# A change to a kernel

A Trainium2 kernel in Tile. Each change is traced through the code before it is run; then its result is given, and at the end why.

## The inputs

From the reference program:

~~~python
D_MODEL = 1024
BATCH = 1
SEQ = 2048
DEPTH = 1
GRID_W = 64
MIX_WIDTH = 2 * D_MODEL
HG_WIDTH = MIX_WIDTH // 2
HG_HEAD_DIM = 128
HG_HEADS = HG_WIDTH // HG_HEAD_DIM
HG_CHUNK = 32
NA_WIDTH = MIX_WIDTH - HG_WIDTH
NA_HEAD_DIM = 64
NA_HEADS = NA_WIDTH // NA_HEAD_DIM
NA_ROWS_MAX = 8
NA_KC = 16
NA_SPAN = 2 * NA_KC
IN_COLS = 5 * HG_WIDTH + 4 * NA_WIDTH
ADA_COLS = 3 * D_MODEL
DEEPNORM_ALPHA = (2 * DEPTH) ** 0.25
DEEPNORM_BETA = (8 * DEPTH) ** -0.25
LN_EPS = 1e-5
RMS_EPS = 1e-6
kernel_name = "hymba_hgrn2_natten_deepnorm_encoder"
_drawn_inputs = setup_inputs
def setup_inputs(seed: int = 0) -> dict:
    key = jax.random.key(seed)
    ks = jax.random.split(key, 12)
    f32 = jnp.float32
    x = jax.random.normal(ks[0], (BATCH, SEQ, D_MODEL), f32)
    c = jax.random.normal(ks[1], (BATCH, D_MODEL), f32)
    ada_w = jax.random.normal(ks[2], (DEPTH, D_MODEL, ADA_COLS), f32) * D_MODEL ** -0.5
    ada_b = jax.random.normal(ks[3], (DEPTH, ADA_COLS), f32) * 0.02
    w_in = jax.random.normal(ks[4], (DEPTH, D_MODEL, IN_COLS), f32) * D_MODEL ** -0.5
    lb_logits = jax.random.normal(ks[5], (2, DEPTH, HG_WIDTH), f32)
    hg_norm_g = 1.0 + 0.02 * jax.random.normal(ks[6], (DEPTH, HG_HEAD_DIM), f32)
    rpb = jax.random.normal(ks[7], (DEPTH, NA_HEADS, 2 * NA_ROWS_MAX - 1, 2 * NA_KC - 1), f32) * 0.1
    w_out = jax.random.normal(ks[8], (DEPTH, MIX_WIDTH, D_MODEL), f32) * (MIX_WIDTH ** -0.5 * DEEPNORM_BETA)
    ln_g = 1.0 + 0.02 * jax.random.normal(ks[9], (DEPTH, D_MODEL), f32)
    ln_b = 0.02 * jax.random.normal(ks[10], (DEPTH, D_MODEL), f32)
    return {"x": x, "c": c, "ada_w": ada_w, "ada_b": ada_b, "w_in": w_in, "lb_logits": lb_logits,
            "hg_norm_g": hg_norm_g, "rpb": rpb, "w_out": w_out, "ln_g": ln_g, "ln_b": ln_b}
def setup_inputs(seed=0):
    import zlib
    import numpy as np
    out = dict(_drawn_inputs(seed))
    spreads = {}
    factors = {'ada_b': 4.584, 'hg_norm_g': 68.912, 'rpb': 62.222, 'ln_g': 22.032, 'ln_b': 23.242}
    for name, (base, spread) in spreads.items():
        noise = np.random.default_rng([zlib.crc32(name.encode()), seed]).standard_normal(out[name].shape)
        drawn = base * np.exp(spread * noise) if base else spread * noise
        out[name] = __import__('jax').numpy.asarray(drawn.astype(out[name].dtype))
    for name, factor in factors.items():
        out[name] = (out[name] * factor).astype(out[name].dtype)
    return out
~~~

## The kernel

This version passes the check below.

~~~python
import math
from contextlib import ExitStack, contextmanager
import concourse.bass as bass
import concourse.tile as tile
from concourse import mybir
from concourse.masks import make_identity
from concourse._compat import with_exitstack
F32 = mybir.dt.float32
F32R = mybir.dt.float32r
U32 = mybir.dt.uint32
AF = mybir.ActivationFunctionType
ALU = mybir.AluOpType
PSUM = bass.MemoryType.PSUM
D = 1024
SEQ = 2048
P = 128
KT = D // P
HALF = 1024
GRP = 512
NHEAD = 8
NPAIR = 8
GW = 64
BIG = -1.0e30
ECAP = 1.0e18
ALPHA = 2.0 ** 0.25
LN_EPS = 1e-5
PRI = 1500
RMS_EPS = 1e-6
KS = (0, 8, 24, 32)
@with_exitstack
def body(ctx: ExitStack, tc: tile.TileContext, t):
    nc = tc.nc
    dve, act, pool, pe = nc.vector, nc.scalar, nc.gpsimd, nc.tensor
    dma = nc.sync.dma_start
    x, out = t["x"], t["out"]
    cp = ctx.enter_context(tc.tile_pool(name="cp", bufs=1))
    pp = ctx.enter_context(tc.tile_pool(name="pp", bufs=2, space=PSUM))
    main = ctx.enter_context(ExitStack())
    hp = main.enter_context(tc.tile_pool(name="hp", bufs=1))
    wp = main.enter_context(tc.tile_pool(name="wp", bufs=2))
    sh = main.enter_context(tc.tile_pool(name="sh", bufs=2))
    cur = {}
    @contextmanager
    def psum_phase(name, psb, pmap={}):
        with tc.tile_pool(name="p" + name, bufs=1, space=PSUM, reuse_waits="tile") as q:
            cur.update(psum=q, ps=psb, map=pmap)
            yield
    @contextmanager
    def phase(name, bufs, smap={}):
        with tc.tile_pool(name=name, bufs=1, reuse_waits="tile") as p:
            cur.update(pool=p, bufs=bufs, smap=smap, lo=pool if name[0] == "h" else dve)
            yield
    def dram(name, shape, dt=F32):
        if name in t:
            return t[name]
        return nc.dram_tensor(name, shape, dt, kind="Internal").ap()
    yq = [dram(f"yq{i}", (P, 4, SEQ)) for i in range(4)]
    yT = [yq[i // 4][:, i % 4, :] for i in range(16)]
    gate_d = dram("gate_d", (8, P))
    hs = [dram(f"hs{k}", (P, 2, HALF)) for k in range(KT)]
    op_d = [dram(f"op{i}", (P, HALF)) for i in range(NHEAD)]
    qb_d = [dram(f"qb{i}", (P, HALF)) for i in range(NHEAD)]
    sg_d = [dram(f"sgd{i}", (P, HALF)) for i in range(NHEAD)]
    nq_d = [dram(f"nq{i}", (P, 512)) for i in range(NPAIR)]
    nk_d = [dram(f"nk{i}", (P, 768)) for i in range(NPAIR)]
    nv_d = [dram(f"nv{i}", (P, 768)) for i in range(NPAIR)]
    ng_d = [dram(f"ng{i}", (P, 512)) for i in range(NPAIR)]
    tedge = dram("tedge", (NPAIR, 3, 16, 15, 2, 32))
    tint = dram("tint", (NPAIR, 3, 16, 22, 2, 32))
    cnt = [0]
    def nm(s):
        cnt[0] += 1
        return f"{s}_{cnt[0]}"
    def tl(tag, dt=F32, shape=None):
        if tag in cur["smap"]:
            tag = cur["smap"][tag]
            return sh.tile([P, 512], dt, tag=tag, name=nm(tag), bufs=SH[tag])
        return cur["pool"].tile([P, 512] if shape is None else shape, dt, tag=tag, name=nm(tag), bufs=cur["bufs"].get(tag, 1))
    def short(dt=F32):
        return tl("s", dt)
    def ps(tag="mx"):
        if tag == "pj":
            return pp.tile([P, 512], F32, tag=tag, name=nm("pj"))
        tag = cur["map"].get(tag, tag)
        return cur["psum"].tile([P, 512], F32, tag=tag, name=nm("ps"), bufs=cur["ps"][tag])
    act.preload_act_table_set("natural_log_exp_and_others")
    ident = cp.tile([P, P], F32, name="ident")
    make_identity(nc, ident)
    ones = cp.tile([P, P], F32R, name="ones")
    pool.memset(ones.bitcast(F32), 1.0)
    eps_ln = cp.tile([P, 1], F32, name="eps_ln")
    pool.memset(eps_ln, LN_EPS)
    eps_rms = cp.tile([P, 1], F32, name="eps_rms")
    pool.memset(eps_rms, RMS_EPS)
    adab = cp.tile([P, 24], F32, name="adab")
    dma(adab, t["ada_b"])
    shift = cp.tile([P, KT], F32, name="shift")
    scale1 = cp.tile([P, KT], F32, name="scale1")
    gatec = cp.tile([P, KT], F32, name="gatec")
    mod = {}
    def mod_init():
        c = mod["c"] = tl("cb", shape=[P, D])
        dma(c, t["c"].to_broadcast([P, D]))
        r = tl("ada", shape=[P, D])
        act.activation(r, c, AF.Exp, scale=-1.0)
        sigmoid(r)
        dve.tensor_mul(c, c, r)
    def modcol(j, dst, plus):
        w = tl("ada", shape=[P, D])
        dma(w, t["ada_w"][j])
        s = cp.tile([P, 1], F32, tag="mods", name=nm("mods"), bufs=4)
        if plus and j < 8 + MODP:
            pool.tensor_tensor(w, w, mod["c"], op=ALU.mult)
            act.activation(w, w, AF.Copy, accum_out=s)
        else:
            dve.tensor_tensor_reduce(w, w, mod["c"], scale=1.0, scalar=0.0, op0=ALU.mult, op1=ALU.add, accum_out=s)
        dve.scalar_tensor_tensor(dst, s, plus, adab[:, j:j + 1], op0=ALU.add, op1=ALU.add)
    def modgate():
        for m in range(8):
            modcol(16 + m, gatec[:, m:m + 1], 0.0)
        dma(gate_d.rearrange("m p -> p m"), gatec)
    def rstd_of(dst, var, epst, scale, newton=True):
        n = dst.shape[1]
        v = cp.tile([P, n], F32, tag="rs_v", name=nm("v"), bufs=4)
        dve.tensor_scalar(v, var, scale, epst, op0=ALU.mult, op1=ALU.add)
        l = cp.tile([P, n], F32, tag="rs_l", name=nm("l"), bufs=4)
        act.activation(l, v, AF.Ln)
        act.activation(dst, l, AF.Exp, scale=-0.5)
        dve.tensor_mul(l, dst, dst)
        dve.tensor_mul(l, l, v)
        dve.tensor_scalar(l, l, -0.5, 1.5, op0=ALU.mult, op1=ALU.add)
        dve.tensor_mul(dst, dst, l)
    def ln_tile(src, dst, on_act=0):
        st = cp.tile([P, 2, 6], F32, tag="bnst", name=nm("bnst"), bufs=4)
        for i in range(2):
            dve.bn_stats(st[:, i, :], src[i])
        mv = cp.tile([P, 2], F32, tag="bnmv", name=nm("bnmv"), bufs=4)
        dve.bn_aggr(mv, st)
        r = cp.tile([P, 1], F32, tag="bnr", name=nm("bnr"), bufs=4)
        rstd_of(r, mv[:, 1:2], LN_EPS, 1.0)
        if on_act:
            b = cp.tile([P, 1], F32, tag="bnr", name=nm("bnr"), bufs=4)
            dve.scalar_tensor_tensor(b, mv[:, 0:1], -1.0, r, op0=ALU.mult, op1=ALU.mult)
        for i in range(2):
            if i < on_act:
                act.activation(dst[i], src[i], AF.Identity, scale=r, bias=b)
            else:
                dve.tensor_scalar(dst[i], src[i], mv[:, 0:1], r, op0=ALU.subtract, op1=ALU.mult)
    def xhat_tiles(g):
        xs = []
        for i in range(4):
            xt = [tl("x"), tl("x")]
            r0 = g * GRP + i * P
            for a in range(2):
                dma(xt[a], x[r0:r0 + P, a * 512:(a + 1) * 512])
            ln_tile(xt, xt, ONACT)
            xs.append(xt)
        return xs
    def h_piece(xs, k, hi, lo, e_lo):
        pt = ps("pt")
        for i in range(4):
            pe.transpose(pt[:, i * P:(i + 1) * P], xs[i][k // 4][:, (k % 4) * P:(k % 4 + 1) * P], ident)
        tmp = short()
        act.activation(tmp, pt, AF.Identity, scale=scale1[:, k:k + 1], bias=shift[:, k:k + 1])
        dve.tensor_copy(hi, tmp)
        e_lo.tensor_tensor(lo, tmp, hi, op=ALU.subtract)
    hts = {}
    RL = 1
    ONACT = 2
    MODP = 4
    def h_alloc():
        for g in range(2):
            for k in range(KT):
                for s in range(2):
                    hts[g, k, s] = hp.tile([P, GRP], F32R, tag=f"h{g}_{k}_{s}", name=nm("h"))
    def load_split(src, nb, alloc=None, pri=PRI):
        his, los = [], []
        with tc.high_priority(offset=pri):
            for i in range(nb):
                raw = wp.tile([P, 512], F32, tag="wraw", name=nm("wr"))
                dma(raw, src(i))
                if alloc:
                    hi, lo = alloc("wh"), alloc("wl")
                else:
                    hi = wp.tile([P, 512], F32R, tag="whi", name=nm("wh"), bufs=3)
                    lo = wp.tile([P, 512], F32R, tag="wlo", name=nm("wl"), bufs=3)
                act.activation(hi, raw, AF.Copy)
                (cur["lo"] if not alloc or i else pool).tensor_tensor(lo, raw, hi, op=ALU.subtract)
                his.append(hi)
                los.append(lo)
        return his, los
    def proj_mm(pz, his, los, g, k):
        wh = his[k // 4][:, (k % 4) * P:(k % 4 + 1) * P]
        wl = los[k // 4][:, (k % 4) * P:(k % 4 + 1) * P]
        for n, (a, b) in enumerate(((wh, hts[g, k, 0]), (wh, hts[g, k, 1]), (wl, hts[g, k, 0]))):
            pe.matmul(pz, a, b, start=(k == 0 and n == 0), stop=(k == KT - 1 and n == 2))
    def proj(ct):
        wv = t["w_in"][ct]
        his, los = load_split(lambda i: wv[:, i * 512:(i + 1) * 512], 2)
        for g in range(2):
            pz = ps("pj")
            for k in range(KT):
                proj_mm(pz, his, los, g, k)
            yield pz
    lbt = cp.tile([P, 16], F32, name="lbt")
    l1m = cp.tile([P, 16], F32, name="l1m")
    def lower_bounds():
        lg = cp.tile([P, 16], F32, name="lbl")
        dma(lg, t["lb_logits"])
        dve.tensor_tensor(lbt, lg, lg, op=ALU.subtract)
        act.activation(lbt, lbt, AF.Exp)
        dve.reciprocal(lg, lbt)
        dve.tensor_mul(lbt, lbt, lg)
        dve.tensor_tensor(lbt, lbt, lbt, op=ALU.subtract)
        dve.tensor_scalar(l1m, lbt, -1.0, 1.0, op0=ALU.mult, op1=ALU.add)
        act.activation(l1m, l1m, AF.Ln)
    normg = cp.tile([P, 1], F32, name="normg")
    dma(normg, t["hg_norm_g"])
    sfb, pdb, pd_i, msk = [], [], [0], {}
    def hgrn_init():
        p = cur["pool"]
        for n, shape in (("mska", [P, P]), ("mskd", [P, 2, 32]), ("msks", [P, 32])):
            msk[n] = p.tile(shape, F32, tag=n, name=n)
            dma(msk[n], t[n])
        for i in range(2):
            b = p.tile([P, 2 * P], F32, tag=f"pdb{i}", name=f"pdb{i}")
            pool.memset(b, 0.0)
            pdb.append(b)
        for u in range(NHEAD):
            sfb.append(p.tile([P, P], F32, tag=f"sfb{u}", name=f"sfb{u}"))
    def sigmoid(e):
        dve.tensor_scalar_min(e, e, ECAP)
        act.activation(e, e, AF.Ln, bias=1.0)
        act.activation(e, e, AF.Exp, scale=-1.0)
    def rms_out(u, g, o_sb, sg, tok):
        sq = tl("t")
        act.activation(sq, o_sb, AF.Square)
        pss = ps("ss")
        sh_ = tl("rh", F32R)
        dve.tensor_copy(sh_, sq)
        pe.matmul(pss, ones, sh_, start=True, stop=False)
        sl_ = tl("rl", F32R)
        (pool if RL else dve).tensor_tensor(sl_, sq, sh_, op=ALU.subtract)
        pe.matmul(pss, ones, sl_, start=False, stop=True)
        r = tl("t")
        act.activation(r, pss, AF.Ln, scale=1.0 / 128.0, bias=eps_rms)
        act.activation(r, r, AF.Exp, scale=-0.5)
        dve.tensor_mul(r, r, o_sb)
        yv = tl("t")
        pool.tensor_tensor(yv, r, sg, op=ALU.mult)
        dma(yT[u][:, tok:tok + 512], yv)
    def v4(tl, b):
        return tl.rearrange("p (n c) -> p n c", c=b)
    def hgrn_proj(u, half):
        st = {"e": {}, "q": [], "vt": [], "sg": []}
        for d, c0 in ((0, 2048), (1, 3072)):
            pz = list(proj((c0 + u * P) // P))
            with tc.high_priority(offset=PRI):
                for g in range(2):
                    e = tl("e")
                    act.activation(e, pz[g], AF.Exp, scale=-1.0)
                    st["e"][d, g] = e
        pq = list(proj(u))
        with tc.high_priority(offset=PRI):
            for g in range(2):
                q = tl("q")
                dve.tensor_copy(q, pq[g])
                st["q"].append(q)
        pi = list(proj((1024 + u * P) // P))
        with tc.high_priority(offset=PRI):
            for g in range(2):
                v = tl("vt")
                act.activation(v, pi[g], AF.Copy)
                st["vt"].append(v)
        pg = list(proj((4096 + u * P) // P))
        for g in range(2):
            with tc.high_priority(offset=PRI):
                gt = tl("gt")
                act.activation(gt, pg[g], AF.Copy, scale=normg[:, 0:1])
                r = tl("gt")
                act.activation(r, pg[g], AF.Exp, scale=-1.0)
            sigmoid(r)
            sg = tl("sg")
            pool.tensor_tensor(sg, gt, r, op=ALU.mult)
            st["sg"].append(sg)
        return st
    def hgrn(u, half, st):
        zs, qs, vts, sgs = st["e"], st["q"], st["vt"], st["sg"]
        S = {}
        if half == 1:
            S[0, 0] = sfb[u]
        ubs, decs, qibs, os_, vs = {}, {}, {}, {}, {}
        decb_all = tl("decb", shape=[P, 8])
        for g in range(2):
            q, vt = qs[g], vts[g]
            pv = ps("tr")
            for b in range(4):
                pe.transpose(pv[:, b * P:(b + 1) * P], vt[:, b * P:(b + 1) * P], ident)
            v = tl("v")
            act.activation(v, pv, AF.Copy)
            cs, ks = {}, {}
            for d in range(2):
                col = d * 8 + u
                e = zs[d, g]
                dve.tensor_scalar_min(e, e, ECAP)
                L = tl("g")
                act.activation(L, e, AF.Ln, bias=1.0)
                c = tl("c")
                act.activation(c, e, AF.Ln, scale=lbt[:, col:col + 1], bias=1.0)
                r = tl("g")
                act.activation(r, L, AF.Exp, scale=-1.0, bias=l1m[:, col:col + 1])
                k = e
                pool.tensor_tensor(k, e, r, op=ALU.mult)
                for b in range(4):
                    lo, hi = b * P, (b + 1) * P
                    if d == 0:
                        sl = slice(lo, hi)
                    else:
                        sl = slice(hi - 1, lo - 1 if lo else None, -1)
                    dve.tensor_tensor_scan(c[:, sl], c[:, sl], L[:, sl], 0.0, op0=ALU.add, op1=ALU.subtract)
                cs[d], ks[d] = c, k
            us = {}
            for d in range(2):
                c, k = cs[d], ks[d]
                last = 127 if d == 0 else 0
                ei = tl("ei")
                act.activation(ei, c, AF.Exp)
                dec = tl("dec", shape=[P, 4])
                dve.tensor_copy(dec, v4(ei, P)[:, :, last])
                decs[d, g] = dec
                if d == 1:
                    dve.tensor_copy(decb_all[:, g * 4:g * 4 + 4], v4(ei, P)[:, :, last])
                qi = tl(f"qi{d}")
                dve.tensor_mul(qi, q, ei)
                qibs[d, g] = qi
                de = tl("de")
                pool.tensor_tensor(v4(de, P), v4(c, P)[:, :, last:last + 1].to_broadcast([P, 4, P]), v4(c, P), op=ALU.subtract)
                act.activation(de, de, AF.Exp)
                dve.tensor_mul(de, k, de)
                pk = ps("tr")
                for b in range(4):
                    pe.transpose(pk[:, b * P:(b + 1) * P], de[:, b * P:(b + 1) * P], ident)
                ke = tl("ke")
                act.activation(ke, pk, AF.Copy)
                pu = ps("pu")
                for b in range(4):
                    pe.matmul(pu[:, b * P:(b + 1) * P], ke[:, b * P:(b + 1) * P], v[:, b * P:(b + 1) * P], start=True, stop=True)
                if d == 0:
                    for b in range(4):
                        bb = g * 4 + b
                        if half == 0 and bb == 7:
                            sn = sfb[u]
                        else:
                            sn = tl("Sf", shape=[P, P])
                        if (0, bb) in S:
                            dve.scalar_tensor_tensor(sn, S[0, bb], dec[:, b:b + 1], pu[:, b * P:(b + 1) * P], op0=ALU.mult, op1=ALU.add)
                        else:
                            dve.tensor_copy(sn, pu[:, b * P:(b + 1) * P])
                        S[0, bb + 1] = sn
                else:
                    if g == 0:
                        ub = tl("ub")
                        act.activation(ub, pu, AF.Copy)
                        ubs[g] = ub
                    else:
                        ubs[g] = pu
            pb = ps("pb")
            pa = ps("pa")
            for d in range(2):
                c, k = cs[d], ks[d]
                mid = 7 if d == 0 else 8
                d0 = tl("d0")
                dve.tensor_tensor(v4(d0, 16), v4(c, 16), v4(c, 16)[:, :, mid:mid + 1].to_broadcast([P, 32, 16]), op=ALU.subtract)
                eq = tl("d0")
                act.activation(eq, d0, AF.Exp)
                act.activation(d0, d0, AF.Exp, scale=-1.0)
                dve.tensor_mul(eq, eq, q)
                pool.tensor_tensor(d0, d0, k, op=ALU.mult)
                for b in range(4):
                    for j in range(4):
                        o0 = b * P + j * 32
                        dst = pb[j * 32:(j + 1) * 32, d * P + b * 32:d * P + (b + 1) * 32]
                        pe.matmul(dst, d0[:, o0:o0 + 32], eq[:, o0:o0 + 32], start=True, stop=True, skip_group_check=True, tile_position=(0, j * 32))
            for w in (16, 32, 64):
                n2 = 512 // (2 * w)
                xq, xk = tl("x"), tl("x")
                cv = {d: cs[d].rearrange("p (n s c) -> p n s c", s=2, c=w) for d in range(2)}
                kv = {d: ks[d].rearrange("p (n s c) -> p n s c", s=2, c=w) for d in range(2)}
                xqv = xq.rearrange("p (n s c) -> p n s c", s=2, c=w)
                xkv = xk.rearrange("p (n s c) -> p n s c", s=2, c=w)
                rf = cv[0][:, :, 0, w - 1:w].to_broadcast([P, n2, w])
                rb = cv[1][:, :, 1, 0:1].to_broadcast([P, n2, w])
                dve.tensor_tensor(xkv[:, :, 0, :], rf, cv[0][:, :, 0, :], op=ALU.subtract)
                dve.tensor_tensor(xqv[:, :, 1, :], cv[0][:, :, 1, :], rf, op=ALU.subtract)
                pool.tensor_tensor(xkv[:, :, 1, :], rb, cv[1][:, :, 1, :], op=ALU.subtract)
                pool.tensor_tensor(xqv[:, :, 0, :], cv[1][:, :, 0, :], rb, op=ALU.subtract)
                act.activation(xk, xk, AF.Exp)
                act.activation(xq, xq, AF.Exp)
                dve.tensor_mul(xkv[:, :, 0, :], xkv[:, :, 0, :], kv[0][:, :, 0, :])
                dve.tensor_mul(xkv[:, :, 1, :], xkv[:, :, 1, :], kv[1][:, :, 1, :])
                dve.tensor_mul(xq, xq, q)
                for b in range(4):
                    m = max(w, 32)
                    for j in range(P // m):
                        s0 = j * m
                        t0 = s0 if w == 16 else (j ^ 1) * m
                        pe.matmul(pa[s0:s0 + m, b * P + t0:b * P + t0 + m], xk[:, b * P + s0:b * P + s0 + m],
                                  xq[:, b * P + t0:b * P + t0 + m], start=True, stop=True, skip_group_check=True, tile_position=(0, s0))
            pm = tl("pm")
            dve.copy_predicated(v4(pm, P), msk["mska"].rearrange("p (o c) -> p o c", o=1).to_broadcast([P, 4, P]).bitcast(U32), v4(pa, P))
            pd = pdb[pd_i[0] % 2]
            pd_i[0] += 1
            for d in range(2):
                dve.copy_predicated(v4(pd[:, d * P:(d + 1) * P], 32), msk["mskd"][:, d:d + 1, :].to_broadcast([P, 4, 32]).bitcast(U32), v4(pb[:, d * P:(d + 1) * P], 32))
            ps_ = tl("pd", shape=[P, P])
            dve.tensor_tensor(ps_, pd[:, 0:P], pd[:, P:2 * P], op=ALU.add)
            for j in range(4):
                sl = slice(j * 32, (j + 1) * 32)
                dve.copy_predicated(v4(pm, P)[sl, :, sl], msk["msks"][sl].rearrange("p (o c) -> p o c", o=1).to_broadcast([32, 4, 32]).bitcast(U32), v4(ps_, 32)[sl])
            po = ps("po")
            for b in range(4):
                sl = slice(b * P, (b + 1) * P)
                bb = g * 4 + b
                has_f = (0, bb) in S
                has_b = not (g == 1 and b == 3)
                pe.matmul(po[:, sl], v[:, sl], pm[:, sl], start=(b == 0), stop=not (has_f or has_b), skip_group_check=True)
                if has_f:
                    pe.matmul(po[:, sl], S[0, bb], qibs[0, g][:, sl], start=False, stop=not has_b, skip_group_check=True)
            os_[g] = po
        R = None
        if half == 0:
            ds_ = tl("dsuf", shape=[P, 8])
            pool.memset(ds_[:, 7:8], 1.0)
            for b in range(6, -1, -1):
                dve.tensor_mul(ds_[:, b:b + 1], ds_[:, b + 1:b + 2], decb_all[:, b + 1:b + 2])
        for g in (1, 0):
            po = os_[g]
            for b in range(3, -1, -1):
                sl = slice(b * P, (b + 1) * P)
                if R is not None:
                    pe.matmul(po[:, sl], R, qibs[1, g][:, sl], start=False, stop=True, skip_group_check=True)
                if half == 0 and g == 0 and b == 0:
                    break
                rn = tl("Sb", shape=[P, P])
                if R is None:
                    dve.tensor_copy(rn, ubs[g][:, sl])
                else:
                    dve.scalar_tensor_tensor(rn, R, decs[1, g][:, b:b + 1], ubs[g][:, sl], op0=ALU.mult, op1=ALU.add)
                R = rn
            ob = tl("t")
            act.activation(ob, po, AF.Copy)
            tk = slice(g * 512, (g + 1) * 512)
            if half == 0:
                dma(op_d[u][:, tk], ob)
                dma(sg_d[u][:, tk], sgs[g])
                qb = tl("t")
                for b in range(4):
                    sl = slice(b * P, (b + 1) * P)
                    pool.tensor_scalar(qb[:, sl], qibs[1, g][:, sl], ds_[:, g * 4 + b:g * 4 + b + 1], 1.0, op0=ALU.mult, op1=ALU.mult)
                dma(qb_d[u][:, tk], qb)
            else:
                rms_out(u, g, ob, sgs[g], HALF + g * 512)
        if half == 1:
            for g in range(2):
                tk = slice(g * 512, (g + 1) * 512)
                qb, o1, sg = tl("cl"), tl("cl"), tl("cl")
                dma(qb, qb_d[u][:, tk])
                dma(o1, op_d[u][:, tk])
                dma(sg, sg_d[u][:, tk])
                po = ps("pc")
                pe.matmul(po, R, qb, start=True, stop=True)
                dve.tensor_tensor(o1, po, o1, op=ALU.add)
                rms_out(u, g, o1, sg, g * 512)
    def bias_fill():
        bigt = tl("s")[:, 0:448]
        pool.memset(bigt, BIG)
        rows = tint.rearrange("a j q r h k -> (a j q) (r h k)").rearrange("(x y) m -> y x m", y=P)
        src = bigt.rearrange("p (o m) -> p o m", o=1).to_broadcast([P, 3, 448])
        dma(rows[:, :, 0:448], src)
        dma(rows[:, :, 960:1408], src)
    def bias_tables(hg):
        rp = cp.tile([120, 31], F32, tag="rp", name=nm("rp"))
        dma(rp, t["rpb"][hg])
        nbt = tl("nb", shape=[P, 1536])
        pool.memset(nbt, BIG)
        def put(j, i0, i1, kc0, dk, s0, ds):
            n = i1 - i0
            o = j * 512 + i0 * 32 + kc0
            dst = bass.AP(nbt.tensor, nbt[:, o:o + 1].offset, [[nbt.ap[0][0], 120], [32 + dk, n], [1, 16]])
            src = bass.AP(rp.tensor, rp[:, s0:s0 + 1].offset, [list(rp.ap[0]), [ds, n], [1, 16]])
            dve.tensor_scalar(dst, src, 8.0, None, op0=ALU.mult)
        put(0, 0, 9, 0, 0, 15, -1)
        put(0, 9, 16, 1, 1, 7, 0)
        put(1, 0, 16, 0, 1, 7, 0)
        put(2, 0, 8, 8, 1, 7, 0)
        put(2, 8, 16, 16, 0, 7, -1)
        for h8 in range(8):
            p, hh = (hg * 8 + h8) // 2, h8 % 2
            src = nbt[h8 * 15 + 3:h8 * 15 + 11].rearrange("p (q k) -> p q k", k=32)
            dma(tint[p].rearrange("j q r h k -> r (j q) h k")[7:15, :, hh, :], src)
            src = nbt[h8 * 15:(h8 + 1) * 15].rearrange("p (q k) -> p q k", k=32)
            dma(tedge[p].rearrange("j q r h k -> r (j q) h k")[:, :, hh, :], src)
    JT = (0, 1, 1, 2)
    def table_ap(tab, nrow, jt, nq, row0, n):
        base = tab[jt, 0, row0, 0, 0:1]
        return bass.AP(tab.tensor, base.offset, [[64, nq], [nrow * 64, 16], [1, n * 64]])
    def load_bias(p, j, kind):
        bt = tl("bias", shape=[P, 15, 2, 32])
        bf = bt.rearrange("p a h k -> p (a h k)")
        jt = JT[j]
        if kind == "mid":
            dma(bf, table_ap(tint[p], 22, jt, 8, 0, 15))
        elif kind == "top":
            dma(bf[0:64, 0:11 * 64], table_ap(tint[p], 22, jt, 4, 4, 11))
            dma(bf[64:128, 0:8 * 64], table_ap(tedge[p], 15, jt, 4, 4, 8))
            pool.memset(bf[64:128, 8 * 64:11 * 64], BIG)
        else:
            pool.memset(bf[0:64, 0:4 * 64], BIG)
            dma(bf[0:64, 4 * 64:12 * 64], table_ap(tedge[p], 15, jt, 4, 0, 8))
            dma(bf[64:128, 0:12 * 64], table_ap(tint[p], 22, jt, 4, 4, 12))
        return bt
    pbuf, pb_i = [], [0]
    def natten_init(n):
        pbuf.clear()
        for i in range(n):
            b = tl("pbuf")
            pool.memset(b[:, 352:512], 0.0)
            pbuf.append(b)
    NCOL = (("q", 5120), ("k", 6144), ("v", 7168), ("g", 8192))
    def evac(pt):
        raw = tl("raw")
        with tc.high_priority(offset=PRI):
            act.activation(raw, pt, AF.Copy)
        return raw
    def natten_mm(p):
        return {n: [evac(z) for z in proj((c + p * P) // P)] for n, c in NCOL}
    def natten_post(p, half, raws):
        for st in natten_stages(p, half, raws):
            pass
        return st
    def natten_steps(p, half):
        raws = {}
        stages = natten_stages(p, half, raws)
        for n, c in NCOL:
            raws[n] = []
            for z in proj((c + p * P) // P):
                raws[n].append(evac(z))
                yield None
            yield next(stages)
    def natten_stages(p, half, raws):
        st = {"Q": {}, "V": {}, "sg": {}}
        def back(src, n0, n1):
            raw = tl("bk")
            dma(raw[:, 0:n1 - n0], src[:, n0:n1])
            return raw
        def gate_of(raw, R):
            sg = tl("sg")
            act.activation(sg, raw, AF.Exp, scale=-1.0)
            sigmoid(sg)
            pool.tensor_tensor(sg, raw, sg, op=ALU.mult)
            st["sg"][R] = sg
        def put_q(raw, R):
            a, b = tl("Q", F32R), tl("Q", F32R)
            rv = raw.rearrange("p (r j c) -> p j r c", j=4, c=16)[:, :, ::-1, :]
            av = a.rearrange("p (j r c) -> p j r c", j=4, c=16)
            bv = b.rearrange("p (j r c) -> p j r c", j=4, c=16)
            dve.tensor_copy(av[0:64], rv[0:64])
            dve.tensor_copy(bv[64:128], rv[64:128])
            dve.tensor_tensor(av[64:128], rv[0:64], av[0:64], op=ALU.subtract)
            dve.tensor_tensor(bv[0:64], rv[64:128], bv[64:128], op=ALU.subtract)
            st["Q"][R] = (a, b)
        r0, r1 = raws["q"]
        if half == 0:
            put_q(r0, 0)
            dma(nq_d[p], r1)
        else:
            put_q(back(nq_d[p], 0, 512), 1)
            put_q(r0, 2)
            put_q(r1, 3)
        yield st
        rows = ((0, 8), (8, 16), (16, 24), (24, 28)) if half else ((0, 12),)
        st["K"] = [(a, b, *(tl(f"{n}{i}", F32R, [P, (b - a) * GW]) for n in ("KA", "KB", "KL"))) for i, (a, b) in enumerate(rows)]
        def put_k(raw, n, off):
            for a, b, KA, KB, KL in st["K"]:
                o0, o1 = max(off, a * GW), min(off + n, b * GW)
                if o0 >= o1:
                    continue
                o, i = slice(o0 - a * GW, o1 - a * GW), slice(o0 - off, o1 - off)
                dve.tensor_copy(KA[0:64, o], raw[0:64, i])
                dve.tensor_copy(KB[64:128, o], raw[64:128, i])
                act.activation(KA[64:128, o], KA[0:64, o], AF.Copy)
                act.activation(KB[0:64, o], KB[64:128, o], AF.Copy)
                pool.tensor_tensor(KL[0:64, o], raw[0:64, i], KA[0:64, o], op=ALU.subtract)
                pool.tensor_tensor(KL[64:128, o], raw[64:128, i], KB[64:128, o], op=ALU.subtract)
        r0, r1 = raws["k"]
        if half == 0:
            put_k(r0, 512, 0)
            dma(nk_d[p][:, 0:256], r0[:, 256:512])
            put_k(r1, 256, 512)
            dma(nk_d[p][:, 256:768], r1)
        else:
            put_k(back(nk_d[p], 0, 512), 512, 0)
            put_k(back(nk_d[p], 512, 768), 256, 512)
            put_k(r0, 512, 768)
            put_k(r1, 512, 1280)
        yield st
        def put_v(raw, n, chunk):
            nr = n // GW
            rv = raw[:, 0:n].rearrange("p (r c) -> p r c", c=GW)
            ws = []
            for ks_, st_ in ((0, 32), (8, 16)):
                w = tl("vw1" if ks_ else "vw0")
                wv = w.rearrange("p (w r c) -> p w r c", w=2, c=32)[:, :, 0:nr, :]
                src = bass.AP(rv.tensor, rv[:, 0, ks_:ks_ + 1].offset, [list(rv.ap[0]), [st_, 2], [GW, nr], [1, 32]])
                (dve if ks_ else pool).tensor_scalar(wv, src, 1.0, 1.0, op0=ALU.mult, op1=ALU.mult)
                ws.append(w)
            for c in range(nr // 4):
                pv = ps("pt")
                for j in range(4):
                    w, i = ((ws[0], 0), (ws[1], 0), (ws[1], 1), (ws[0], 1))[j]
                    o = i * 256 + c * P
                    pe.transpose(pv[:, j * P:(j + 1) * P], w[:, o:o + P], ident)
                vt = tl("V2" if chunk + c > 4 else "V")
                act.activation(vt, pv, AF.Copy)
                st["V"][chunk + c] = vt
        r0, r1 = raws["v"]
        if half == 0:
            put_v(r0, 512, 0)
            dma(nv_d[p][:, 0:256], r0[:, 256:512])
            put_v(r1, 256, 2)
            dma(nv_d[p][:, 256:768], r1)
        else:
            put_v(back(nv_d[p], 0, 512), 512, 0)
            put_v(back(nv_d[p], 512, 768), 256, 2)
            put_v(r0, 512, 3)
            put_v(r1, 512, 5)
        yield st
        r0, r1 = raws["g"]
        if half == 0:
            gate_of(r0, 0)
            dma(ng_d[p], r1)
        else:
            gate_of(back(ng_d[p], 0, 512), 1)
            gate_of(r0, 2)
            gate_of(r1, 3)
        yield st
    def natten(p, half, st, fill=lambda: None):
        r_base = 4 if half else 0
        KS_, QS, V, sgs = st["K"], st["Q"], st["V"], st["sg"]
        po = {}
        def tiles(R, j, bt):
            k0, nr = ((0, 11), (4, 15), (12, 15), (20, 12))[R]
            nk = nr * 32
            nch = (nk + P - 1) // P
            pts = []
            scs = [ps("sc"), ps("sc")]
            for lo_ in range(2):
                for a, b, *Ks in KS_:
                    r0, r1 = max(a, k0 - r_base), min(b, k0 - r_base + nr)
                    if r0 >= r1:
                        continue
                    for hh in range(2):
                        qv = QS[R][hh][:, j * P:(j + 1) * P]
                        hs_ = slice(hh * 64, hh * 64 + 64)
                        kv = Ks[2 if lo_ else hh].rearrange("p (r c) -> p r c", c=GW)[:, r0 - a:r1 - a, KS[j]:KS[j] + 32]
                        so = scs[hh][:, (r0 - k0 + r_base) * 32:(r1 - k0 + r_base) * 32]
                        if lo_:
                            pe.matmul(so, qv[hs_], kv[hs_], start=False, stop=True, skip_group_check=True)
                        else:
                            pe.matmul(so, qv, kv, start=r0 == k0 - r_base, stop=False, skip_group_check=True)
            for hh in range(2):
                sc = scs[hh]
                s = pbuf[pb_i[0] % len(pbuf)]
                pb_i[0] += 1
                mx = cp.tile([P, 3], F32, tag="mx", name=nm("mx"), bufs=6)
                dve.tensor_tensor_reduce(s[:, 0:nk].rearrange("p (r c) -> p r c", c=32), sc[:, 0:nk].rearrange("p (r c) -> p r c", c=32),
                                         bt[:, 0:nr, hh, :], scale=-0.125, scalar=3.0e38, op0=ALU.add, op1=ALU.min, accum_out=mx[:, 0:1])
                act.activation(s[:, 0:nk], s[:, 0:nk], AF.Exp, scale=-1.0, bias=mx[:, 0:1], accum_out=mx[:, 1:2])
                dve.reciprocal(mx[:, 2:3], mx[:, 1:2])
                pool.tensor_scalar(s[:, 0:nk], s[:, 0:nk], mx[:, 2:3], 1.0, op0=ALU.mult, op1=ALU.mult)
                ptp = ps("pt")
                for c in range(nch):
                    pe.transpose(ptp[:, c * P:(c + 1) * P], s[:, c * P:(c + 1) * P], ident)
                pt = tl("pt")
                if hh == 0:
                    dve.tensor_copy(pt[:, 0:nch * P], ptp[:, 0:nch * P])
                else:
                    act.activation(pt[:, 0:nch * P], ptp[:, 0:nch * P], AF.Copy)
                pts.append(pt)
            c0 = (k0 - r_base) // 4
            for c in range(nch):
                for hh in range(2):
                    hs_ = slice(hh * 64, hh * 64 + 64)
                    pe.matmul(po[R][hs_, j * P:(j + 1) * P], V[c0 + c][:, j * P + hh * 64:j * P + hh * 64 + 64], pts[hh][:, c * P:(c + 1) * P],
                              start=(c == 0), stop=(c == nch - 1), skip_group_check=True, tile_position=(0, hh * 64))
        def finish(R):
            yv = tl("yv")
            y4 = yv.rearrange("p (r j c) -> p j r c", j=4, c=16)
            o4 = po[R].rearrange("p (j r c) -> p j r c", j=4, c=16)[:, :, ::-1, :]
            s4 = sgs[R].rearrange("p (r j c) -> p j r c", j=4, c=16)
            for j in range(4):
                dve.tensor_tensor(y4[:, j], o4[:, j], s4[:, j], op=ALU.mult)
            dma(yT[8 + p][:, R * 512:(R + 1) * 512], yv)
        if half == 0:
            po[0] = ps("po")
            for j in range(4):
                tiles(0, j, load_bias(p, j, "top"))
            finish(0)
        else:
            po[1], po[2] = ps("po"), ps("po")
            for j in range(4):
                bt = load_bias(p, j, "mid")
                tiles(1, j, bt)
                fill()
                tiles(2, j, bt)
                fill()
            finish(1)
            finish(2)
            po[3] = ps("po")
            for j in range(4):
                tiles(3, j, load_bias(p, j, "bot"))
                fill()
            finish(3)
    SH = {"e": 8, "q": 4, "vt": 2, "gt": 2, "sg": 4}
    HPS = ({"tr": 1, "pu": 1, "pa": 1, "pb": 1, "po": 2}, {"ss": "po", "pc": "po"})
    NPS = {"sc": 2, "pt": 2, "po": 2}
    HB = {"c": 4, "qi0": 1, "qi1": 3, "v": 2, "pm": 1, "ub": 1, "Sf": 6, "Sb": 5, "pd": 1, "dec": 4, "decb": 1, "dsuf": 1, "g": 4, "ei": 1, "de": 2, "ke": 1, "d0": 4, "x": 4, "t": 3, "cl": 3, "rh": 1, "rl": 1}
    SB_ = {"cb": 1, "ada": 5, "x": 16, "w3": 4, "nb": 2}
    NB0 = {"V": 5, "pbuf": 5, "pt": 4, "yv": 1, "bias": 3, "x": 8, "s": 4}
    NB1 = {"V": 6, "pbuf": 6, "pt": 4, "yv": 1, "bias": 3, "Q": 9}
    SMS = {"raw": "e", "s": "sg", "w1": "q", "w2": "vt", "w2l": "gt"}
    SM0 = {"raw": "e", "Q": "q", "sg": "sg", "vw0": "vt", "vw1": "gt", "e": "e", "q": "q", "vt": "vt", "gt": "gt"}
    SMH = {"e": "e", "q": "q", "vt": "vt", "gt": "gt", "sg": "sg", "raw": "e"}
    SM1 = {"raw": "e", "sg": "sg", "vw0": "vt", "vw1": "vt", "bk": "gt", "V2": "q"}
    def startup():
        mod_init()
        xs = {0: xhat_tiles(0)}
        ws = []
        for i, (n, c) in enumerate(NCOL):
            if i == 2:
                xs[1] = xhat_tiles(1)
            wv = t["w_in"][c // P]
            ws.append(load_split(lambda a: wv[:, a * 512:(a + 1) * 512], 2, (lambda a: tl("w2l" if i == 2 and a == "wl" else f"w{i}", F32R)) if i else None, 0))
        acc = {(0, 0): ps("pj"), (1, 0): ps("pj"), (2, 0): ps("sc"), (3, 0): ps("sc"), (0, 1): ps("po"), (1, 1): ps("po")}
        for k in range(KT):
            modcol(k, shift[:, k:k + 1], 0.0)
            modcol(8 + k, scale1[:, k:k + 1], 1.0)
            for g in range(2):
                h_piece(xs[g], k, hts[g, k, 0], hts[g, k, 1], pool)
            for (i, g), pz in acc.items():
                proj_mm(pz, *ws[i], g, k)
        raws = {n: [None, None] for n, _ in NCOL}
        for i, g in ((0, 0), (1, 0), (0, 1), (1, 1), (2, 0), (3, 0)):
            raws[NCOL[i][0]][g] = evac(acc[i, g])
        for i in (2, 3):
            pz = ps("pj")
            for k in range(KT):
                proj_mm(pz, *ws[i], 1, k)
            raws[NCOL[i][0]][1] = evac(pz)
        modgate()
        return raws
    def n0_hook(u):
        if u in (2, 4):
            g = (u - 2) // 2
            xs = xhat_tiles(2 + g)
            for k in range(KT):
                a, b = short(F32R), short(F32R)
                h_piece(xs, k, a, b, pool)
                dma(hs[k][:, 0, g * GRP:(g + 1) * GRP], a.bitcast(F32))
                dma(hs[k][:, 1, g * GRP:(g + 1) * GRP], b.bitcast(F32))
    def mixers(pj, mix, half, st, nxt, hook=None):
        for u in range(8):
            mix(u, half, st)
            if hook:
                hook(u)
            st = pj(u + 1, half) if u < 7 else nxt()
        return st
    def natten_proj(p, half):
        return natten_post(p, half, natten_mm(p))
    h_alloc()
    with psum_phase("n0", NPS):
        with phase("st", SB_, SMS):
            raws = startup()
            bias_fill()
            bias_tables(0)
            bias_tables(1)
            lower_bounds()
        with phase("n0", NB0, SM0):
            natten_init(5)
            st = mixers(natten_proj, natten, 0, natten_post(0, 0, raws), lambda: hgrn_proj(0, 0), n0_hook)
    def half1():
        h_alloc()
        for g in range(2):
            for k in range(KT):
                for s in range(2):
                    dma(hts[g, k, s].bitcast(F32), hs[k][:, s, g * GRP:(g + 1) * GRP])
        return hgrn_proj(0, 1)
    with psum_phase("h", *HPS), phase("h", HB, SMH):
        hgrn_init()
        st = mixers(hgrn_proj, hgrn, 0, st, half1)
        raws = mixers(hgrn_proj, hgrn, 1, st, lambda: natten_mm(0))
    wo, parts = {}, {}
    def load_wo(k, n, hi, lo, eng):
        raw = wp.tile([P, 512], F32, tag="wraw", name=nm("wr")) if k < 8 else tl("wr")
        dma(raw, t["w_out"][k * P:(k + 1) * P, n * 512:(n + 1) * 512])
        act.activation(hi, raw, AF.Copy)
        eng.tensor_tensor(lo, raw, hi, op=ALU.subtract)
        wo[k, n] = (hi, lo)
    def y_load(tt, q, alloc=None):
        raw = wp.tile([P, 512], F32, tag="wraw", name=nm("yr"))
        dma(raw.rearrange("p (a b) -> p a b", b=P), yq[q][:, :, tt * P:(tt + 1) * P])
        if alloc:
            hi, lo = alloc(), alloc()
        else:
            hi = wp.tile([P, 512], F32R, tag="whi", name=nm("yh"), bufs=3)
            lo = wp.tile([P, 512], F32R, tag="wlo", name=nm("yl"), bufs=3)
        act.activation(hi, raw, AF.Copy)
        pool.tensor_tensor(lo, raw, hi, op=ALU.subtract)
        return hi, lo
    def y_mm(pz, n, q, yhl, i, first, last):
        kk = slice(i * P, (i + 1) * P)
        yh, yl = yhl
        wh, wl = wo[q * 4 + i, n]
        pe.matmul(pz, yh[:, kk], wh, start=first, stop=False)
        pe.matmul(pz, yh[:, kk], wl, start=False, stop=False)
        pe.matmul(pz, yl[:, kk], wh, start=False, stop=last)
    def out_part(tt, pz, q0, q1, s0, s1):
        for q in range(q0, q1):
            yhl = y_load(tt, q)
            for i in range(4):
                for n in range(2):
                    y_mm(pz[n], n, q, yhl, i, q == s0 and i == 0, q == s1 - 1 and i == 3)
    def out_early(tt):
        pz = [ps("pj"), ps("pj")]
        out_part(tt, pz, 0, 2, 0, 2)
        parts[tt] = [evac(z) for z in pz]
    def out_last(tt, pz):
        yhl = [y_load(tt, q, lambda: tl("yl", F32R)) for q in range(4)]
        for n in range(2):
            for q in range(4):
                for i in range(4):
                    y_mm(pz[n], n, q, yhl[q], i, q == 0 and i == 0, q == 3 and i == 3)
    def out_fin(tt, pz, lng, lnb, gt):
        tk = slice(tt * P, (tt + 1) * P)
        xt = [tl("xt"), tl("xt")]
        st = cp.tile([P, 2, 6], F32, tag="bnst", name=nm("bnst"), bufs=4)
        for n in range(2):
            dma(xt[n], x[tk, n * 512:(n + 1) * 512])
        for n in range(2):
            tmp = tl("tmp")
            if tt in parts:
                dve.tensor_tensor(tmp, pz[n], parts[tt][n], op=ALU.add)
                dve.tensor_tensor(tmp, tmp, gt[n], op=ALU.mult)
            else:
                dve.tensor_tensor(tmp, pz[n], gt[n], op=ALU.mult)
            dve.scalar_tensor_tensor(xt[n], xt[n], ALPHA, tmp, op0=ALU.mult, op1=ALU.add)
            dve.bn_stats(st[:, n, :], xt[n])
        mv = cp.tile([P, 2], F32, tag="bnmv", name=nm("bnmv"), bufs=4)
        dve.bn_aggr(mv, st)
        r = cp.tile([P, 1], F32, tag="bnr", name=nm("bnr"), bufs=4)
        rstd_of(r, mv[:, 1:2], LN_EPS, 1.0)
        for n in range(2):
            dve.scalar_tensor_tensor(xt[n], xt[n], mv[:, 0:1], lng[n], op0=ALU.subtract, op1=ALU.mult)
        for n in range(2):
            dve.scalar_tensor_tensor(xt[n], xt[n], r, lnb[n], op0=ALU.mult, op1=ALU.add)
            dma(out[tk, n * 512:(n + 1) * 512], xt[n])
    NE = 3
    with psum_phase("n1", NPS), phase("n1", NB1, SM1):
        natten_init(6)
        st = natten_post(0, 1, raws)
        for u in range(8):
            steps = natten_steps(u + 1, 1) if u < 7 else iter(())
            nxt = [None]
            def fill():
                nxt[0] = next(steps, nxt[0]) or nxt[0]
            natten(u, 1, st, fill)
            st = nxt[0]
        for k in range(8):
            for n in range(2):
                hi, lo = (hp.tile([P, GRP], F32R, tag=f"h{n}_{k}_{s}", name=nm("wo")) for s in range(2))
                load_wo(k, n, hi, lo, pool if n else dve)
        for tt in range(NE):
            out_early(tt)
    OB = {"xt": 6}
    SMO = {"raw": "e", "yl": "e", "lnc": "sg", "lnd": "gt", "tmp": "vt", "wr": "q"}
    with psum_phase("wo", {"mx": 6}), phase("wo", OB, SMO):
        pzs = {}
        for tt in (NE, NE + 1):
            pzs[tt] = [ps("mx"), ps("mx")]
            out_part(tt, pzs[tt], 0, 2, 0, 4)
        for k in range(8, 16):
            for n in range(2):
                load_wo(k, n, tl(f"wh{k}_{n}", F32R), tl(f"wl{k}_{n}", F32R), pool if n else dve)
        cst = []
        gate_row = gate_d.rearrange("m p -> (m p)").rearrange("(o n) -> o n", o=1)
        for src, tag in ((t["ln_g"], "lnc"), (t["ln_b"], "lnc"), (gate_row, "lnd")):
            cst.append([tl(tag), tl(tag)])
            for i in range(2):
                dma(cst[-1][i], src[:, i * 512:(i + 1) * 512].to_broadcast([P, 512]))
        for tt in (NE, NE + 1):
            out_part(tt, pzs[tt], 2, 4, 0, 4)
            out_fin(tt, pzs[tt], *cst)
        for tt in range(NE):
            pz = [ps("mx"), ps("mx")]
            out_part(tt, pz, 2, 4, 2, 4)
            out_fin(tt, pz, *cst)
        for tt in range(NE + 2, 16):
            pz = [ps("mx"), ps("mx")]
            if tt < 15:
                out_part(tt, pz, 0, 4, 0, 4)
            else:
                out_last(tt, pz)
            out_fin(tt, pz, *cst)
def _arrays(inp):
    import numpy as np
    f = {k: np.asarray(v) for k, v in inp.items()}
    a = {}
    a["x"] = f["x"].reshape(SEQ, D)
    a["c"] = f["c"].reshape(1, D)
    a["ada_w"] = f["ada_w"].reshape(D, 24, P).transpose(1, 2, 0)
    a["ada_b"] = f["ada_b"].reshape(24, P).T
    a["w_in"] = f["w_in"].reshape(KT, P, 72, P).transpose(2, 1, 0, 3).reshape(72, P, D)
    a["lb_logits"] = f["lb_logits"].reshape(16, P).T
    a["hg_norm_g"] = f["hg_norm_g"].reshape(P, 1)
    a["rpb"] = f["rpb"].reshape(2, 120, 31)
    a["w_out"] = f["w_out"].reshape(2 * D, D)
    a["ln_g"] = f["ln_g"].reshape(1, D)
    a["ln_b"] = f["ln_b"].reshape(1, D)
    s = np.arange(P)
    i, j = s[:, None], s[None, :]
    a["mska"] = (i // 16 != j // 16).astype(np.float32)
    i, j = s[:, None] % 32, np.arange(32)[None, :]
    same = i // 16 == j // 16
    a["mskd"] = np.stack([same & (i <= j), same & (i >= j)], 1).astype(np.float32)
    a["msks"] = same.astype(np.float32)
    return {k: np.ascontiguousarray(v) for k, v in a.items()}
def kernel(**inputs):
    import concourse.bacc as _bacc
    from concourse.bass_utils import run_bass_kernel_spmd as _run
    nc = _bacc.Bacc("TRN2", target_bir_lowering=False, num_devices=1)
    arrays, t = {}, {}
    for name, a in _arrays(inputs).items():
        arrays[f"in_{name}"] = a
        t[name] = nc.dram_tensor(f"in_{name}", a.shape, mybir.dt.from_np(a.dtype), kind="ExternalInput").ap()
    t["out"] = nc.dram_tensor("out_0", (SEQ, D), F32, kind="ExternalOutput").ap()
    with tile.TileContext(nc, schedule_with_timeline_sim=True) as tc:
        body(tc, t)
    r = _run(nc, [arrays], core_ids=[0])
    return r.results[0]["out_0"].reshape(1, SEQ, D)
~~~

## The check

Each version is built for the chip and then run in the instruction-level simulator with its race detector on. The run must end, and the outputs must be finite and agree with the reference within bounds. A version can fail by a data race, a semaphore race, a deadlock, NaN or inf, wrong values, a read of memory that it has not written, or a refusal by the build. The simulator fills memory that was never written with NaN and refuses most reads of bytes that still belong to an earlier tile. Tile gives a tile its slot at its first write; tiles of one tag take their slots in the order in which the code first writes them, while other ready work may be reordered; a deadlock over slots is found when the kernel is built.

## Change 1, to the kernel above

~~~diff
--- before.py
+++ after.py
@@ -721,7 +721,7 @@
                 tiles(3, j, load_bias(p, j, "bot"))
                 fill()
             finish(3)
-    SH = {"e": 8, "q": 4, "vt": 2, "gt": 2, "sg": 4}
+    SH = {"e": 8, "q": 3, "vt": 2, "gt": 2, "sg": 4}
     HPS = ({"tr": 1, "pu": 1, "pa": 1, "pb": 1, "po": 2}, {"ss": "po", "pc": "po"})
     NPS = {"sc": 2, "pt": 2, "po": 2}
     HB = {"c": 4, "qi0": 1, "qi1": 3, "v": 2, "pm": 1, "ub": 1, "Sf": 6, "Sb": 5, "pd": 1, "dec": 4, "decb": 1, "dsuf": 1, "g": 4, "ei": 1, "de": 2, "ke": 1, "d0": 4, "x": 4, "t": 3, "cl": 3, "rh": 1, "rl": 1}
~~~

### Trace

1. The diff has one hunk: `SH["q"]` goes from 4 to 3. The alias maps lead four tag uses to it: `w1` (SMS), `Q` and `q` (SM0, SMH), `V2` (SM1), `wr` (SMO). Each tile is [P, 512] at 4 bytes, so SBUF falls by 2 KiB per partition. No shape, index, PSUM tag or explicit semaphore changes. Other `sh` tags keep e 8, vt 2, gt 2, sg 4.

2. Startup. For i=1, `load_split(..., 2, lambda a: tl(... f"w{i}"))` makes four `w1` tiles: hi0, lo0, hi1, lo1. Three slots hold the first three, so lo1 must wait for hi0 or lo0. `proj_mm` takes `his[k // 4]`: block 0 serves k=0..3 and block 1 serves k=4..7. The last reads of hi0 are in (1,0) and (1,1) at k=3; the first read of lo1 is at k=4. Among the w1 readers the order therefore has no cycle.

3. Does lo1's delay hold something that k=0..3 needs? Its writer is `.tensor_tensor(lo, raw, hi, op=ALU.subtract)` on DVE, because the inner i is 1 and `cur["lo"]` is DVE in phase "st". The work for k=0..3 includes DVE layer norms of `xs[1]`, written later in the code. They do not read lo1, and other ready work may be scheduled ahead of a write that has no slot. lo1 also keeps the second `wraw` of i=1 alive, one of two slots. The loads for i=2 and i=3 pass one at a time through the other: each raw is freed once its hi and lo are made. Their targets are w2 in vt (2), w2l in gt (2) and w3 (4), all with room. PE then reaches k=3, hi0 is freed, lo1 is written, and k=4 runs. Slower, but it finishes.

4. Phase n0. `put_q` makes two Q tiles for each pair. With pair 0 in two slots, pair 1's a takes the third and b waits for `natten(0)`, which `mixers` emits before `pj(1)`. The same holds for a middle pair, and for pair 7 against `hgrn_proj(0, 0)`. There, a waiting q copy keeps a `pj` bank, but half-0 `natten` allocates no `pj`.

5. Phase h. Each unit has two q tiles. Unit u+1's first takes the spare slot, and its second waits for the last `dve.tensor_mul(xq, xq, q)` of `hgrn(u)`. `hgrn` uses tr, pu, pa, pb, po and aliases, never `pj`; its e, vt and sg tiles were produced earlier. This holds for u=0, 3 and 7 and for `half1`.

6. Phase n1 is different, since `fill()` puts pair u+1's stages inside `natten(u)`. Chunks 5 and 6 use `tl("V2" if chunk + c > 4 else "V")`, two per pair. The steps are 3 per projection, 12 in all; the v stage is fill 9, after `tiles(3, 0)`. `tiles(3, j)` has k0=20, so c0=4 and nch=3: chunks 4, 5 and 6 of pair u are still read for j=1..3. The slots are 5u, 6u and 5(u+1); 6(u+1) waits for readers later in the code.

7. Can those readers run while it waits? The pending `act.activation(vt, pv, AF.Copy)` holds one of two PSUM `pt` banks. `tiles(3, 1)` then needs `ptp` for hh=0 and hh=1. Each is transposed and copied to SBUF before the next must exist, and the copies go to the separate SBUF tag `pt` (4). So the single remaining bank can serve both, provided slots come from whichever is free. A fixed rotation would demand the held bank for the second `ptp` and close a cycle. Tile's allocator takes slots from a free pool, so the free bank is reused; then `po[3]` matmuls finish j=1, 2, 3, and 5u and 6u are freed.

8. Other resources at that point: chunk 4u plus five new V make 6 of 6; the vw tiles are freed by transposes already issued; sg at fill 12 has three new plus R=3's old one, 4 of 4. None needs 6(u+1). For u=7 `steps` is empty, so nothing waits. For u=0 the V2 tiles follow q tiles already consumed.

9. Phase wo: each `wr` is loaded, read twice and freed, so 16 pass through three slots.

10. Data safety: every reuse goes through Tile's release and its generated semaphores, so fewer slots add waits and no unordered access.

11. Forecast: a pass. The riskiest point is 6(u+1) in n1, closed by one-at-a-time use of `ptp = ps("pt")` with the other bank free; a slot deadlock at build is the remaining risk, with startup's lo1 second.

Verdict before the run: it passes the check (chance of passing: 70 in 100).

### Result

The version passed the check.

## Why change 1 passed

A near version deadlocked:

~~~text
DeadlockException: Deadlock detected!
Tile sg_5476_27216 (needed by I-27218, InstDMACopy from kernel.py::899) is waiting for a slot of tag 'sg' of pool 'sh' (bufs=3); all of that tag's slots are held by sg_5473_27211, sg_5474_27212, sg_5475_27215.
Tile xt_5574_27812 (needed by I-27815, InstDMACopy from kernel.py::848) is waiting for a slot of tag 'xt' of pool 'wo' (bufs=6); all of that tag's slots are held by xt_5486_27284, xt_5501_27375, xt_5518_27468, xt_5535_27563, xt_5551_27657, xt_5552_27658.
[cut]
~~~

From that version to this one:

~~~diff
--- before.py
+++ after.py
@@ -722,5 +722,5 @@
                 fill()
             finish(3)
-    SH = {"e": 8, "q": 4, "vt": 2, "gt": 2, "sg": 3}
+    SH = {"e": 8, "q": 3, "vt": 2, "gt": 2, "sg": 4}
     HPS = ({"tr": 1, "pu": 1, "pa": 1, "pb": 1, "po": 2}, {"ss": "po", "pc": "po"})
     NPS = {"sc": 2, "pt": 2, "po": 2}
~~~

The rule, from the code and the message: a tag may have fewer slots than tiles if the tile that waits is not needed to free an earlier one.

The tightest place for `q` is phase n1. In `put_v`, the line `vt = tl("V2" if chunk + c > 4 else "V")` makes chunks 5 and 6 at fill 9, while `tiles(3, j)` of the current pair still reads its own 5 and 6. The new chunk 6 waits and likely holds one `pt` bank. The copies from `ptp` into the separate SBUF tag `pt` let both heads pass through the other bank, so `finish(3)` is reached and the slots free. The four `w1` tiles also fit: the first block's last reads, at k=3, precede the fourth tile's first, at k=4.

The near version breaks the rule with `"sg": 3`. In wo, `"lnc": "sg"` and `cst.append([tl(tag), tl(tag)])` make two tiles each for `ln_g` and `ln_b`, and every `out_fin` up to tt=15 reads them. The message matches: sg_5476_27216 waits while sg_5473_27211, sg_5474_27212 and sg_5475_27215 hold all three slots. The `xt` tiles pile up behind it, likely for lack of `lnb[1]`. Here `"sg": 4` holds all four, and the one `q` user in wo, `wr`, is short-lived.

On a chip. No chip run of this version is shown, and a pass in the simulator leaves that open.

The trace in hindsight. The forecast was right. Steps 6 and 7 decided it: the late `V2` tile waits only on readers that can still run through the free `pt` bank. Step 1, "four tag uses", is false: five names lead to `q`, namely `w1`, `Q`, `q`, `V2` and `wr`. Step 5, "the last `dve.tensor_mul(xq, xq, q)` of `hgrn(u)`", is false: the next unit's second tile can take the slot of the g=0 tile, whose last read is the w=64 multiply of g=0. Step 7's free-pool choice of bank rested on builder behaviour outside the printed code; the pass shows no slot deadlock there and settles the startup doubt about lo1. Step 8 counted `sg` in n1 only; the four lasting `lnc` tiles in wo went unmentioned.

To carry over. When a shared tag loses a slot, count in every phase's alias map the tiles alive together, and ask whether the waiting tile is itself needed before an earlier one is released. Short-lived tiles that can be released without the waiting tile then only queue, while constants kept to the end, such as the four `lnc` tiles, need a slot each.
